# A change to a kernel

A Trainium2 kernel in raw Bass. Each change is traced through the code before it is run; then its result is given, and at the end why.

## The inputs

From the reference program:

~~~python
D_MODEL = 1024
BATCH = 1
SEQ = 256
DEPTH = 2
CHUNK = 64
Q_BLOCK = 128
N_MIXERS = 3
EPS = 1e-6
RET_HEADS = 4
RET_DK = D_MODEL
RET_DV = 2 * D_MODEL
RET_HK = RET_DK // RET_HEADS
RET_HV = RET_DV // RET_HEADS
RET_IN = 2 * RET_DK + 2 * RET_DV
ROPE_BASE = 10000.0
FOX_HEADS = 16
FOX_HD = 64
FOX_W = FOX_HEADS * FOX_HD
FOX_IN = 4 * FOX_W + FOX_HEADS
FOX_FORGET_BIAS = 2.0
GLA_HEADS = 4
GLA_DK = D_MODEL // 2
GLA_DV = D_MODEL
GLA_HK = GLA_DK // GLA_HEADS
GLA_HV = GLA_DV // GLA_HEADS
GLA_RANK = 16
GLA_TAU = 16.0
GLA_IN = 2 * GLA_DK + 2 * GLA_DV + GLA_RANK
MAX_POS_OFFSET = 100000
DEEPNORM_ALPHA = (2.0 * DEPTH) ** 0.25
DEEPNORM_BETA = (8.0 * DEPTH) ** -0.25
LN_EPS = 1e-5
NEG_INF = -1e30
CONV_KERNEL = 31
SHORT_KERNEL = 3
NSA_HEADS = 16
NSA_KV_HEADS = 4
NSA_GROUP = NSA_HEADS // NSA_KV_HEADS
HEAD_DIM = D_MODEL // NSA_HEADS
CMP_BLOCK = 32
CMP_STRIDE = 16
SLC_BLOCK = 64
SLC_TOP_N = 16
SLC_FORCED_LOCAL = 2
FORCE_BONUS = 1e4
WINDOW = 512
NSA_QBLK = 64
def setup_inputs(seed=0):
    out = dict(first_inputs(seed))
    for name, value in second_inputs(seed + 1).items():
        if name != "x":
            out[name + "_2"] = value
    return out
def setup_inputs(seed=0):
    import zlib
    import numpy as np
    out = dict(_drawn_inputs(seed))
    spreads = {}
    factors = {'norm_g': 3.479,
     'fox_b_f': 3.172,
     'fox_q_gain': 8.0,
     'fox_k_gain': 8.0,
     'final_g': 48.484,
     'conf_b_dw_2': 36.952,
     'conf_ln_g_2': 93.876,
     'conf_ln_b_2': 109.505}
    for name, (base, spread) in spreads.items():
        noise = np.random.default_rng([zlib.crc32(name.encode()), seed]).standard_normal(out[name].shape)
        drawn = base * np.exp(spread * noise) if base else spread * noise
        out[name] = __import__('jax').numpy.asarray(drawn.astype(out[name].dtype))
    for name, factor in factors.items():
        out[name] = (out[name] * factor).astype(out[name].dtype)
    return out
~~~

## The kernel

This version passes the check below. Parts that the changes do not touch are left out, as marked.

~~~python
from contextlib import ExitStack
import numpy as np
import concourse.bass as bass
from concourse import mybir
F32 = mybir.dt.float32
I32 = mybir.dt.int32
ACT = mybir.ActivationFunctionType
ALU = mybir.AluOpType
AX = mybir.AxisListType
P = 128
D = 1024
KB = D // P
T = 256
NT = T // P
# ... lines 15 to 29 left out
LN_EPS = 1e-5
ALPHA = float((2.0 * 2) ** 0.25)
BIG = 1e30
RING = 3
UNITS = 4
MOD_BUFS = 5
COLS = 512
ROWS = 4
# ... lines 38 to 60 left out
    half = RHK // 2
# ... lines 62 to 85 left out
CHUNK_AT = {key: n for n, key in enumerate(PLAN)}
PRE = len(PLAN)
# ... lines 88 to 139 left out
BANK_AT = {(name, i): n for n, (name, i, _) in enumerate(BANKS)}
# ... lines 141 to 150 left out
def unit_counted(u):
    name, i = PLAN[u // 2]
    if name in OUT_BANKS:
        return (name, i + 1) in CHUNK_AT or (u % 2 == 0 and (name, i) != ("ffn_down", FB // ROWS))
# ... lines 155 to 157 left out
def unit_bank(u):
    name, i = PLAN[u // 2]
    if name in OUT_BANKS:
# ... lines 161 to 168 stand in the diff
        def sb(name, shape, dt=F32):
            return ctx.enter_context(nc.sbuf_tensor(name, shape, dt))
        def sem(name):
            return ctx.enter_context(nc.semaphore(name))
        ring = sb("ring", [P, RING, ROWS * D])
        F32R = mybir.dt.float32r
        units_at = nc.sbuf_base
        units = sb("units", [P, UNITS, 2, ROWS * D // 2], F32R)
# ... lines 177 to 206 left out
        stats = sb("stats", [P, NT, 2, 6])
        meanvar = sb("meanvar", [P, NT, 2])
# ... lines 209 to 214 left out
        def region(at, *shape):
            n = int(np.prod(shape))
            v = R[:, at:at + n]
            if len(shape) == 2:
                return v.rearrange("p (a b) -> p a b", a=shape[0])
            if len(shape) == 3:
                return v.rearrange("p (a b c) -> p a b c", a=shape[0], b=shape[1])
            return v
# ... lines 223 to 229 left out
        xn = region(0, NT, D)
# ... lines 231 to 239 left out
        acc = region(12288, 3 * D)
        decay = region(12288, RH, T)
# ... lines 242 to 248 stand in the diff
        fq_tok, fk_tok = region(0, NT, D), region(2048, NT, D)
# ... lines 250 to 258 left out
        conf_n = region(4336, NT, D)
# ... lines 260 to 264 left out
        final_row = region(14336, D)
# ... lines 266 to 272 left out
        x5T = region(4096, KB, T)
# ... lines 274 to 286 left out
        weights_used = sem("weights_used")
# ... lines 288 to 298 left out
        rows_loaded = sem("rows_loaded")
        final_loaded = sem("final_loaded")
        decay_loaded = sem("decay_loaded")
        bank_filled = sem("bank_filled")
# ... lines 303 to 313 left out
        acc_clear = sem("acc_clear")
# ... lines 315 to 317 left out
        xn_ready = sem("xn_ready")
# ... lines 319 to 321 left out
        x_ready = sem("x_ready")
# ... lines 323 to 352 left out
        out_written = sem("out_written")
        vector_step = sem("vector_step")
# ... lines 355 to 373 left out
        def as_rows(flat, n):
            return flat.rearrange("p (r n) -> p r n", r=n)
# ... lines 376 to 381 left out
        def pre_load(n):
# ... lines 383 to 388 left out
            blocks = chunk_blocks(n)
            return as_rows(ring[:, s], ROWS)[:, 0:blocks, :], rows(ROW_SOURCES[name], ROWS * i, blocks)
        def unit_parts(n, half):
            size = ROWS * D // 2
            src = ring[:, n % RING, half * size:(half + 1) * size]
            dst = [units[:, (2 * n + half) % UNITS, i, :] for i in range(2)]
# ... lines 395 to 399 left out
        def used_units(n):
# ... lines 401 to 407 left out
            blocks = chunk_blocks(n)
# ... lines 409 to 422 left out
        def sweeps(eng, body, before=None):
# ... lines 424 to 435 left out
        block = ctx.enter_context(nc.Block())
        @block.sync
        def _(sp):
            def load_mod(n):
                k, half = n // 2, n % 2
                if n >= 2:
                    sp.wait_ge(mod_used, n - 1)
                sp.dma_start(mod_w[:, n % 2, :], t["mod_w"][1, k * P:(k + 1) * P, half * 1536:(half + 1) * 1536]
                             ).then_inc(mod_filled[n % 2], 16)
            for lo, src in ((V_C, t["c"]), (V_NORM, t["norm_g"]), (V_CB, t["conf_b_dw_2"]),
                            (V_CG, t["conf_ln_g_2"]), (V_CBETA, t["conf_ln_b_2"]),
                            (V_SC, t["sc_w_conv_2"][0]), (V_DW, t["conf_w_dw_2"][0])):
                sp.dma_start(vec_rows[lo:lo + src.shape[0], :], src).then_inc(vec_loaded, 16)
            sp.dma_start(const[:, :], t["const"]).then_inc(const_loaded, 16)
            for k in range(KB):
                if k >= MOD_BUFS:
                    sp.wait_ge(first_used, k - MOD_BUFS + 1)
                sp.dma_start(mod_first[:, k % MOD_BUFS, :], t["mod_w"][0, k * P:(k + 1) * P, :]
                             ).then_inc(first_filled[k % MOD_BUFS], 16)
            for n in range(PRE):
                if n >= RING:
                    sp.wait_ge(unit_ready, 2 * (n - RING) + 2)
                dst, src = pre_load(n)
                sp.dma_start(dst, src).then_inc(slot_filled[n % RING], 16)
# ... lines 460 to 462 left out
            def expert(e, q, more, number):
                for j in range(PER_EXPERT):
                    sp.wait_ge(unit_ready, e * (2 * PER_EXPERT) + 2 * (PRE + j - RING) + 2)
                    if j < 2 * PAIRS:
                        w = t["moe_w_gate_2"] if j % 2 == 0 else t["moe_w_up_2"]
                        src = w[0].rearrange("e (k p) n -> e p k n", p=P)[
                            bass.ds(e - number * NE, 1), :, :, (j // 2) * COLS:(j // 2 + 1) * COLS]
                        dst = as_cols(ring[:, (PRE + j) % RING], KB)
                    else:
                        r = (j - 2 * PAIRS) * ROWS
                        src = t["moe_w_down_2"][0].rearrange("e (r p) n -> e p r n", p=P)[
                            bass.ds(e - number * NE, 1), :, r:r + ROWS, :]
# ... lines 475 to 483 stand in the diff
            def take_bank(name, i):
                n = BANK_AT[name, i]
                if n >= NBANK:
                    who, count = emptied_by(n - NBANK)
                    pe.wait_ge(emptied[who], count)
                return psum[:, n % NBANK, :]
            def wait_emptied(name, i):
                who, count = emptied_by(BANK_AT[name, i])
                pe.wait_ge(emptied[who], count)
            def unit(n, half, view):
                pe.wait_ge(unit_ready, 2 * n + half + 1)
                return [view(units[:, (2 * n + half) % UNITS, i, :]) for i in range(2)]
            def product(dst, left, right, first, last):
# ... lines 497 to 512 stand in the diff
                for half in range(2):
                    w = unit(n, half, lambda a: as_cols(a, 4))
                    for tt in range(NT):
                        for k in range(4):
                            kk = 4 * half + k
                            left = [xr[:, h, kk, tt * P:(tt + 1) * P] for h in range(2)]
                            last = product(banks[tt], left, [a[:, k, :] for a in w], kk == 0, kk == KB - 1)
                        if half == 1:
                            last.then_inc(bank_filled, 1)
                    if half == 0:
                        last.then_inc(weights_used, 1)
            def feature_chunk(name, i):
                n = CHUNK_AT[name, i]
                w = [unit(n, half, lambda a: as_cols(a, 4)) for half in range(2)]
                for g in range(chunk_width(n) // (2 * P)):
                    b = take_bank(name, 2 * i + g)
                    for j in range(2):
                        c = slice((2 * g + j) * P, (2 * g + j + 1) * P)
                        for k in range(KB):
                            last = product(b[:, j * T:(j + 1) * T], [a[:, k % 4, c] for a in w[k // 4]],
                                           [xr[:, h, k, :] for h in range(2)], k == 0, k == KB - 1)
# ... lines 534 to 551 stand in the diff
            for k in range(KB):
                last = nc.tensor.transpose(b[:, k * NVEC:(k + 1) * NVEC], vec_rows[:, k * P:(k + 1) * P],
                                           ident[0:NVEC, 0:NVEC])
            last.then_inc(bank_filled, 1)
            def modulation_columns(i):
# ... lines 557 to 560 left out
                b = take_bank("mod_cols", i)
                for m in range(2 * KB):
                    last = mm(b[:, m:m + 1], acc[:, m * P:(m + 1) * P], ones[:, 0:1], start=True, stop=True)
                last.then_inc(bank_filled, 1)
            def modulation_gate(i):
                for half in range(2):
                    b = take_bank("mod_gate", 2 * i + half)
# ... lines 568 to 575 stand in the diff
                for c in range(2):
                    feature_chunk(name, c)
# ... lines 578 to 583 left out
            def ret_scores(h):
                b = take_bank("ret_s", h)
# ... lines 586 to 589 left out
                last.then_inc(bank_filled, 1)
# ... lines 591 to 593 left out
            for h in range(RH):
# ... lines 595 to 598 left out
                b = take_bank("ret_o", 2 * h)
                mm(b, p[:, 0:P], rv[:, 0, cols_h], start=True, stop=True).then_inc(bank_filled, 1)
                b = take_bank("ret_o", 2 * h + 1)
                mm(b, p[:, P:2 * P], rv[:, 0, cols_h], start=True, stop=False)
                mm(b, p[:, 2 * P:3 * P], rv[:, 1, cols_h], start=False, stop=True).then_inc(bank_filled, 1)
            for h in range(RH):
                pe.wait_ge(ret_u_ready, 2 * (h + 1))
                for g in range(2 * h, 2 * h + 2):
                    b = take_bank("ret_uT", g)
# ... lines 608 to 610 left out
                                                       rg[:, tt, (2 * g + j) * P:(2 * g + j + 1) * P], ident)
                    last.then_inc(bank_filled, 1)
# ... lines 613 to 620 stand in the diff
            for tt in range(NT):
                for k in range(KB):
# ... lines 623 to 625 left out
            last.then_inc(bank_filled, 1)
# ... lines 627 to 634 left out
            b = take_bank("fox_cum", 0)
# ... lines 636 to 640 left out
            mm(b[0:FH, 2 * P:3 * P], logf[:, 1, :], tri, start=False, stop=True).then_inc(bank_filled, 1)
# ... lines 642 to 645 left out
            def fox_scores(h):
# ... lines 647 to 653 left out
                last.then_inc(bank_filled, 1)
            def fox_turn(h):
                b = take_bank("fox_pT", h)
# ... lines 657 to 659 left out
                last.then_inc(bank_filled, 1)
            def fox_read(pair):
                b = take_bank("fox_o", pair)
# ... lines 663 to 668 left out
                last.then_inc(bank_filled, 1)
            wait_emptied("fox_kT", 3)
            for i in range(FH + 3):
# ... lines 672 to 674 left out
                    fox_turn(i - 2)
                if i >= 4 and i % 2 == 0:
# ... lines 677 to 684 stand in the diff
                feature_chunk("conf_a", c)
            wait_emptied("conf_a", 3)
            for k8 in range(CONV_BY_VECTOR, KB):
                b = take_bank("conf_taps", k8)
# ... lines 689 to 694 left out
                last.then_inc(bank_filled, 1)
            for g in range(4):
                tt, half = g // 2, g % 2
                b = take_bank("conf_cT", g)
                pe.wait_ge(conv_ready, 4 if half == 0 else CONV_BY_VECTOR)
                if half == 1:
                    wait_emptied("conf_taps", KB - 1)
# ... lines 702 to 729 stand in the diff
                for k in range(KB):
                    last = mm(b[:, tt * NE:(tt + 1) * NE], x5T[:, k, tt * P:(tt + 1) * P], w_router[:, k, :],
                              start=(k == 0), stop=(k == KB - 1))
            last.then_inc(bank_filled, 1)
            chosen = rt[:, 9]
            pe.wait_ge(mask_ready, 1)
            b = take_bank("rank", 0)
# ... lines 737 to 740 left out
            mm(b[:, 2 * NE:3 * NE], ones, chosen[:, 1, :], start=False, stop=True).then_inc(bank_filled, 1)
# ... lines 742 to 754 left out
            def wide_product(e, q, j):
# ... lines 756 to 759 left out
                for half in range(2):
# ... lines 761 to 764 left out
                    last.then_inc(weights_used if half == 0 else gu_filled, 1)
            def expert(e, q, more, number):
# ... lines 767 to 786 left out
                for k in range(EB):
# ... lines 788 to 801 left out
                    if k % 2 == 1 and k < EB - 1:
                        last.then_inc(weights_used, 1)
# ... lines 804 to 819 left out
        def _(act):
# ... lines 821 to 829 left out
            def bank(name, i):
                n = BANK_AT[name, i]
                act.wait_ge(bank_filled, n + 1)
# ... lines 833 to 835 left out
            def wait_emptied(name, i):
                who, count = emptied_by(BANK_AT[name, i])
                act.wait_ge(emptied[who], count)
            split = [0]
            def highs_until(n):
                for m in range(split[0], n + 1):
                    act.wait_ge(slot_filled[m % RING], 16 * (m // RING + 1))
                    parts = used_units(m)
                    for half, narrow in parts:
                        if 2 * m + half >= UNITS:
                            act.wait_ge(*released(2 * m + half - UNITS))
                        src, dst = unit_parts(m, half)
                        if narrow:
# ... lines 849 to 856 stand in the diff
            def high_affine(name):
# ... lines 858 to 864 left out
            def high_in(name, dst, n=4):
                for g in range(n):
                    nc.scalar.copy(dst[:, 2 * g:2 * g + 2, :], pairs(bank(name, g))).then_inc(bank_high, 1)
            act.wait_ge(x_loaded, 16)
            square_rows(xn)
# ... lines 870 to 873 left out
            act.wait_ge(ang_ready, 1)
# ... lines 875 to 883 stand in the diff
            wait_emptied("ret_k", RH - 1)
            for c in range(4):
# ... lines 886 to 888 left out
                highs_until(CHUNK_AT["ret_v", c] + 2)
            act.wait_ge(mod_used, 2 * KB)
            for c in range(4):
# ... lines 892 to 895 left out
                    act.dma_start(decay, t["decay"].rearrange("p (h n) -> p h n", h=RH)).then_inc(decay_loaded, 16)
# ... lines 897 to 904 stand in the diff
                for c in range(2):
# ... lines 906 to 912 left out
                    highs_until(CHUNK_AT[name, c] + 2)
# ... lines 914 to 918 left out
            for c in range(2):
# ... lines 920 to 922 left out
                highs_until(CHUNK_AT["fox_v", c] + 2)
            for c in range(2):
# ... lines 925 to 927 left out
                highs_until(CHUNK_AT["fox_g", c] + 2)
            for i in range(FH + 2):
                if i < FH:
                    act.wait_ge(logits_ready, i + 1)
                    if i >= 2:
                        act.wait_ge(bank_filled, BANK_AT["fox_pT", i - 2] + 1)
# ... lines 934 to 937 left out
                if i >= 2:
                    h = i - 2
                    if h >= 4:
# ... lines 941 to 953 stand in the diff
                at = V_DW + n % TAPS
# ... lines 955 to 959 left out
            high_in("x2T", xr[:, 0])
            highs_until(CHUNK_AT["fox_out", 1] + 2)
            for c in range(2):
# ... lines 963 to 965 left out
                highs_until(CHUNK_AT["conf_g", c] + 2)
                highs_until(CHUNK_AT["conf_a", c] + 2)
# ... lines 968 to 971 left out
            for n in range(DIAGS, DIAG_COUNT):
                before = n - DIAGS
                if before % TAPS == TAPS - 1:
                    act.wait_ge(bank_filled, BANK_AT["conf_taps", CONV_BY_VECTOR + before // TAPS] + 1)
# ... lines 976 to 982 left out
            for g in range(4):
                b = pairs(bank("conf_nT", g))
# ... lines 985 to 991 left out
                last.then_inc(emptied["A"], 1)
# ... lines 993 to 999 stand in the diff
                for i in range(2 * c, min(2 * c + 2, FB // 2)):
# ... lines 1001 to 1004 left out
                highs_until(CHUNK_AT["ffn_gate", c] + 2)
                highs_until(CHUNK_AT["ffn_up", c] + 2)
# ... lines 1007 to 1013 stand in the diff
            for c in range(2):
                for i in range(2):
                    nc.scalar.copy(sc_c[:, c, 2 * i:2 * i + 2, :], pairs(bank("sc_c", 2 * c + i))
                                   ).then_inc(emptied["A"], 1)
# ... lines 1018 to 1024 stand in the diff
            act.wait_ge(lg_ready, 1)
            nc.scalar.activation(rt[:, 11, :, 0], rt[:, 10, :, 0], ACT.Exp).then_inc(lg_exp, 1)
            act.wait_ge(emptied["D"], ALL_EMPTIED["D"])
            act.dma_start(out_g, t["ln_ffn_g_2"][1:2, :].to_broadcast([P, D])).then_inc(rows_loaded, 16)
            act.dma_start(out_b, t["ln_ffn_b_2"][1:2, :].to_broadcast([P, D])).then_inc(rows_loaded, 16)
# ... lines 1030 to 1072 left out
        def _(pool):
# ... lines 1074 to 1076 left out
            for n, name in enumerate(ROOTS):
                if name in ("rms0", "ret0"):
                    i = int(name == "ret0")
                    if i == 0:
                        pool.wait_ge(acc_clear, i + 1)
                        pool.dma_start(acc[0:1, :], t["mod_b"][i:i + 1, :]).then_inc(acc_seeded, 16)
# ... lines 1083 to 1086 left out
                if name == "rms0":
                    pool.wait_ge(acc_clear, 2)
                    pool.dma_start(acc[0:1, :], t["mod_b"][1:2, :]).then_inc(acc_seeded, 16)
        @block.vector
        def _(dve):
            v = nc.vector
            steps = [0]
            def step(ins):
                steps[0] += 1
                ins.then_inc(vector_step, 1)
                dve.wait_ge(vector_step, steps[0])
            def bank(name, i):
                n = BANK_AT[name, i]
                dve.wait_ge(bank_filled, n + 1)
# ... lines 1101 to 1103 left out
            def wait_emptied(name, i):
                who, count = emptied_by(BANK_AT[name, i])
                dve.wait_ge(emptied[who], count)
# ... lines 1107 to 1109 left out
            def lows_until(n):
                for m in range(split[0], n + 1):
                    parts = used_units(m)
                    for half, narrow in parts:
                        dve.wait_ge(unit_high, 2 * m + half + 3 - len(parts))
                        src, dst = unit_parts(m, half)
                        if narrow:
                            src, dst = narrow(src), [narrow(d) for d in dst]
                        low(dst[1], src, dst[0]).then_inc(unit_ready, 3 - len(parts))
                split[0] = max(split[0], n + 1)
# ... lines 1120 to 1125 left out
            def ask_root(name, src, scale, eps):
                n = ROOTS.index(name)
                w = ROOT_WIDTH.get(name, NT)
                v.tensor_scalar(root_in[:, n % 2, 0:w], src, scale, eps, ALU.mult, ALU.add).then_inc(root_asked, 1)
            def root(name):
                n = ROOTS.index(name)
                dve.wait_ge(root_ready, n + 1)
                return root_out[:, n % 2, :]
            def angles():
# ... lines 1135 to 1139 left out
                step(v.tensor_scalar(ang[:, 2, :], ang[:, 1, :], float(1 / (2 * np.pi)), magic, ALU.mult, ALU.add))
                step(v.tensor_scalar(ang[:, 2, :], ang[:, 2, :], magic, None, ALU.subtract))
# ... lines 1142 to 1144 left out
                for c in (c1, c2, c3):
                    step(v.scalar_tensor_tensor(ang[:, 1, :], ang[:, 2, :], -c, ang[:, 1, :], ALU.mult, ALU.add))
                top = 3.1415925
                step(v.tensor_scalar(ang[:, 4, :], ang[:, 1, :], float(np.pi / 2), None, ALU.add))
                step(v.tensor_scalar(ang[:, 5, :], ang[:, 4, :], float(np.pi), float(-2 * np.pi), ALU.is_gt, ALU.mult))
# ... lines 1150 to 1159 stand in the diff
                    dve.wait_ge(c_ready, 1)
                else:
                    dve.wait_ge(first_used, k)
                dve.wait_ge(first_filled[k % MOD_BUFS], 16 * (k // MOD_BUFS + 1))
                v.scalar_tensor_tensor(acc, mod_first[:, k % MOD_BUFS, :], c_act[:, k:k + 1], acc, ALU.mult, ALU.add
                                       ).then_inc(first_used, 1)
            def modulation(n):
# ... lines 1167 to 1170 left out
                a = acc[:, half * 1536:(half + 1) * 1536]
                if n >= 2:
                    dve.wait_ge(mod_used, n - 1)
                v.scalar_tensor_tensor(a, mod_w[:, half, :], c_act[:, k:k + 1], a, ALU.mult, ALU.add
                                       ).then_inc(mod_used, 1)
            def normalise(name, n, dst):
                dve.wait_ge(sumsq_ready, n)
# ... lines 1178 to 1185 stand in the diff
                v.tensor_copy(in_shift[:, :], b[:, 0:KB]).then_inc(emptied["D"], 1)
                wait_emptied("mod_cols", i)
            def low_affine(name):
                for g in range(4):
# ... lines 1190 to 1192 left out
                    for j in range(2):
                        k = 2 * g + j
                        last = v.tensor_scalar(a[:, j, :], b[:, j, :], in_scale[:, k:k + 1], in_shift[:, k:k + 1],
                                               ALU.mult, ALU.add)
# ... lines 1197 to 1203 left out
            def gated_residual(name):
                for i in range(4):
                    xi = x[:, i // 2, (i % 2) * 512:(i % 2 + 1) * 512]
# ... lines 1207 to 1213 stand in the diff
            for k in range(KB):
                modulation_first(k)
# ... lines 1216 to 1226 stand in the diff
                    b = pairs(bank(name, h))
                    c2 = cos.unsqueeze(1).to_broadcast([P, 2, T])
# ... lines 1229 to 1231 left out
                    v.tensor_tensor(dst[:, 2 * h, :], rot[:, 0, 0, :], rot[:, 1, 1, :], ALU.subtract)
                    v.tensor_tensor(dst[:, 2 * h + 1, :], rot[:, 1, 0, :], rot[:, 0, 1, :], ALU.add
                                    ).then_inc(emptied["D"], 1)
                    wait_emptied(name, h)
                    if h % 2 == 1:
                        n = CHUNK_AT[name, h // 2]
                        lows_until(n + 2)
                        for m in mod_steps(n):
                            modulation(m)
            for c in range(4):
                n = CHUNK_AT["ret_v", c]
                lows_until(n + 2)
# ... lines 1244 to 1249 left out
            def ret_decay(h):
# ... lines 1251 to 1253 left out
                if h >= 2:
                    dve.wait_ge(bank_filled, BANK_AT["ret_o", 2 * (h - 2) + 1] + 1)
# ... lines 1256 to 1260 left out
            for h in range(RH):
# ... lines 1262 to 1272 left out
                for tt in range(NT):
                    v.tensor_scalar(half_rows[:, tt, :], b[tt], meanvar[:, tt, 0:1], r[:, tt:tt + 1],
                                    ALU.subtract, ALU.mult).then_inc(emptied["D"], 1)
# ... lines 1276 to 1293 left out
            v.tensor_tensor(f3, f3, b[:, :, 1, :], ALU.add).then_inc(emptied["D"], 1)
# ... lines 1295 to 1298 left out
            def unit_heads(name, key, dst, s):
                for i in range(4):
# ... lines 1301 to 1304 left out
                    v.tensor_reduce(head_sq[:, n % 2, :], fsq[:, n % 2, :].rearrange("p (h d) -> p h d", d=FD),
                                    AX.X, ALU.add).then_inc(fox_sq_used, 1)
# ... lines 1307 to 1316 left out
            v.scalar_tensor_tensor(logf[:, :, :].rearrange("p t h -> p (t h)"), f, 0.0, logf_t[:, 1, :],
                                   ALU.min, ALU.subtract).then_inc(logf_ready, 1)
# ... lines 1319 to 1331 left out
            for i in range(FH + 3):
# ... lines 1333 to 1353 left out
                if i >= 4 and i % 2 == 0:
                    g = (i - 4) // 2
                    u = fgT[:, g, :]
                    step(v.tensor_tensor(u, bank("fox_o", g)[:, 0:T], u, ALU.mult))
                    step(v.tensor_copy(fuT[0][:, g, :], u))
                    low(fuT[1][:, g, :], u, fuT[0][:, g, :]).then_inc(emptied["D"], 1)
            lows_until(CHUNK_AT["fox_out", 1] + 1)
            gated_residual("fox_y")
            dve.wait_ge(sumsq_ready, 3)
            ask_root("final", sumsq[:, :], 1.0, RMS_EPS)
# ... lines 1364 to 1372 stand in the diff
            v.tensor_scalar(vec[:, :, V_DW:V_DW + TAPS], vec[:, :, V_DW:V_DW + TAPS], 0.5, None, ALU.mult
# ... lines 1374 to 1376 left out
            def tap(i, k):
                if k == 0:
                    ins = v.tensor_scalar(conv[:, i, :], u_pad[:, i, 0:T], vec[:, i, V_DW:V_DW + 1],
                                          vec[:, i, V_CB:V_CB + 1], ALU.mult, ALU.add)
                else:
                    dve.wait_ge(vector_step, chain[i])
                    ins = v.scalar_tensor_tensor(conv[:, i, :], u_pad[:, i, k:k + T], vec[:, i, V_DW + k:V_DW + k + 1],
                                                 conv[:, i, :], ALU.mult, ALU.add)
# ... lines 1385 to 1391 left out
            for c in range(2):
                lows_until(CHUNK_AT["conf_g", c] + 2)
                for g in range(2 * c, 2 * c + 2):
                    wait_emptied("conf_g", g)
                    v.scalar_tensor_tensor(u_pad[:, 2 * g:2 * g + 2, TAPS - 1:], half_gate[:, c, 2 * (g % 2):2 * (g % 2) + 2, :],
                                           1.0, pairs(bank("conf_a", g)), ALU.add, ALU.mult).then_inc(emptied["D"], 1)
# ... lines 1398 to 1416 left out
            ask_root("conf", meanvar[:, :, 1], 1.0, LN_EPS)
            r = root("conf")
            for tt in range(NT):
                for half in range(2):
                    v.tensor_scalar(conf_n[:, tt, half * 512:(half + 1) * 512], bank("conf_cT", 2 * tt + half),
                                    meanvar[:, tt, 0:1], r[:, tt:tt + 1], ALU.subtract, ALU.mult
# ... lines 1423 to 1427 left out
            lows_until(CHUNK_AT["conf_out", 1] + 1)
            def layer_norm(name, n, y, z, g_row=rows_gb[:, 0, :], b_row=rows_gb[:, 1, :]):
                for tt in range(NT):
                    for half in range(2):
                        hs = slice(half * 512, (half + 1) * 512)
                        src, tell = y(tt, half)
                        ins = v.scalar_tensor_tensor(z[:, tt, hs], x[:, tt, hs], ALPHA, src, ALU.mult, ALU.add)
                        if tell is None:
                            step(ins)
                        else:
# ... lines 1438 to 1459 stand in the diff
                    return bank(name, i), (emptied["D"], emptied_by(BANK_AT[name, i])[1])
                return y
            layer_norm("mix0", 1, from_banks("conf_y"), region(8448, NT, D))
            low_in("x3T", xr_parts)
            lows_until(CHUNK_AT["conf_out", 1] + 2)
            for c in range(6):
                lows_until(CHUNK_AT["ffn_gate", c] + 2)
# ... lines 1467 to 1474 left out
                lows_until(CHUNK_AT["ffn_up", c] + 2)
            lows_until(CHUNK_AT["ffn_down", 5] + 1)
            layer_norm("ffn0", 2, from_banks("ffn_y"), region(0, NT, D))
            low_in("x4T", xr_parts)
            lows_until(CHUNK_AT["ffn_down", 5] + 2)
# ... lines 1480 to 1521 left out
            v.tensor_tensor(rt[:, CH], rt[:, OH1], rt[:, OH2], ALU.add).then_inc(mask_ready, 1)
            v.tensor_tensor(rt[:, DIF, :, 0], rt[:, E, :, 0], rt[:, M, :, 0], ALU.subtract).then_inc(lg_ready, 1)
# ... lines 1524 to 1548 left out
            def low_unit(e, q, j):
                for half in range(2):
                    dve.wait_ge(unit_high, e * (2 * PER_EXPERT) + 2 * (PRE + j) + half + 1)
                    dst, src = expert_unit_parts(q, j, half, 1)
                    low(dst, src, expert_unit_parts(q, j, half, 0)[0]).then_inc(unit_ready, 1)
# ... lines 1554 to 1603 left out
            def start_second():
                v.tensor_scalar(slot_of[:, :, :], slot_of[:, :, :], float(P), None, ALU.subtract).then_inc(over_done, 1)
# ... lines 1606 to 1637 left out
~~~

## The check

Each version is built for the chip and then run in the instruction-level simulator with its race detector on. The run must end, and the outputs must be finite and agree with the reference within bounds. A version can fail by a data race, a semaphore race, a deadlock, NaN or inf, wrong values, a read of memory that it has not written, or a refusal by the build. The simulator fills memory that was never written with NaN and refuses most reads of bytes that still belong to an earlier tile.

## Change 1, to the kernel above

~~~diff
--- before.py
+++ after.py
@@ -161,8 +161,10 @@
         return BANK_AT[OUT_BANKS[name], 3]
     return BANK_AT[name, min(2 * i + 1, FB // 2 - 1) if name.startswith("ffn") else 2 * i + 1]
 ROOTS = (["rms0"] + [f"ret{h}" for h in range(RH)] + ["rms1"] + [f"fq{i}" for i in range(4)]
-         + [f"fk{i}" for i in range(4)] + ["final", "conf", "mix0", "ffn0", "mix1", "out"])
-ROOT_WIDTH = {**{f"fq{i}": 8 for i in range(4)}, **{f"fk{i}": 8 for i in range(4)}}
+         + [f"fk{i}" for i in range(4)] + ["final", "conf"]
+         + [f"{name}{tt}" for name in ("mix0_", "ffn0_", "mix1_", "out_") for tt in range(NT)])
+ROOT_WIDTH = {**{f"fq{i}": 8 for i in range(4)}, **{f"fk{i}": 8 for i in range(4)},
+              **{name: 1 for name in ROOTS if "_" in name}}
 def build(nc, t, out):
     ctx = ExitStack()
     with ctx:
@@ -242,7 +244,7 @@
         dec_p = region(13312, 2, 3 * P)
         half_rows = X[:, :].rearrange("p (a b) -> p a b", a=2)
         ruT = split_region(0, RV // P, T)
-        y_tmp = region(8192, 2, 512)
+        y_tmp = region(10240, 2, 512)
         wf = region(7424, KB, FH)
         ncumT = X[0:FH, 0:T]
         xn1 = region(8192, NT, D)
@@ -475,9 +477,10 @@
                         dst = as_rows(ring[:, (PRE + j) % RING], ROWS)
                     sp.dma_start(dst, src.rearrange("o p k n -> (o p) k n")).then_inc(slot_filled[(PRE + j) % RING], 16)
             sweeps(sp, expert)
-            sp.wait_ge(x_ready, 5)
-            sp.dma_start(out[0].rearrange("(t p) d -> p t d", p=P), x[:, :, :]).then_inc(out_written, 16)
-            sp.wait_ge(out_written, 16)
+            for tt in range(NT):
+                sp.wait_ge(x_ready, 4 * NT + tt + 1)
+                sp.dma_start(out[0, tt * P:(tt + 1) * P, :], x[:, tt, :]).then_inc(out_written, 16)
+            sp.wait_ge(out_written, NT * 16)
         @block.tensor
         def _(pe):
             mm = nc.tensor.matmul
@@ -497,16 +500,17 @@
                 mm(dst, left[0], right[0], start=first, stop=False)
                 mm(dst, left[0], right[1], start=False, stop=False)
                 return mm(dst, left[1], right[0], start=False, stop=last)
-            def transpose_in(name, src, n=4):
-                for g in range(n):
-                    b = take_bank(name, g)
-                    for j in range(2):
-                        for tt in range(NT):
-                            last = nc.tensor.transpose(b[:, j * T + tt * P:j * T + (tt + 1) * P],
+            def transpose_in(name, src, ready=None):
+                banks = [take_bank(name, g) for g in range(4)]
+                for tt in range(NT):
+                    if ready is not None:
+                        ready(tt)
+                    for g in range(4):
+                        for j in range(2):
+                            last = nc.tensor.transpose(banks[g][:, j * T + tt * P:j * T + (tt + 1) * P],
                                                        src[:, tt, (2 * g + j) * P:(2 * g + j + 1) * P], ident)
-                    last.then_inc(bank_filled, 1)
-            def both(a, *index):
-                return [a[:, i][index] for i in range(2)]
+                        if tt == NT - 1:
+                            last.then_inc(bank_filled, 1)
             def token_chunk(name, i):
                 n = CHUNK_AT[name, i]
                 banks = [take_bank(name, NT * i + tt) for tt in range(NT)]
@@ -534,18 +538,28 @@
                     last.then_inc(bank_filled, 1)
             def out_product(name, src, blocks):
                 banks = [take_bank(OUT_BANKS[name], i) for i in range(4)]
-                for k in range(blocks):
-                    n, half = CHUNK_AT[name, k // ROWS], k % ROWS // 2
+                def block(k, tt, w):
+                    for c in range(2):
+                        last = product(banks[2 * tt + c], [a[:, k, tt * P:(tt + 1) * P] for a in src],
+                                       [a[:, k % 2, c * 512:(c + 1) * 512] for a in w], k == 0, k == blocks - 1)
+                        if k == blocks - 1:
+                            last.then_inc(bank_filled, 1)
+                    return last
+                def weights(k):
+                    return unit(CHUNK_AT[name, k // ROWS], k % ROWS // 2, lambda a: as_rows(a, 2))
+                for k in range(blocks - 4):
                     if k % 2 == 0:
-                        w = unit(n, half, lambda a: as_rows(a, 2))
+                        w = weights(k)
                     for tt in range(NT):
-                        for c in range(2):
-                            last = product(banks[2 * tt + c], [a[:, k, tt * P:(tt + 1) * P] for a in src],
-                                           [a[:, k % 2, c * 512:(c + 1) * 512] for a in w], k == 0, k == blocks - 1)
-                            if k == blocks - 1:
-                                last.then_inc(bank_filled, 1)
-                    if k % 2 == 1 and k < blocks - 1:
+                        last = block(k, tt, w)
+                    if k % 2 == 1:
                         last.then_inc(weights_used, 1)
+                w = [weights(blocks - 4), weights(blocks - 2)]
+                for tt in range(NT):
+                    for k in range(blocks - 4, blocks):
+                        last = block(k, tt, w[(k - blocks + 4) // 2])
+                        if tt == NT - 1 and k == blocks - 3:
+                            last.then_inc(weights_used, 1)
             pe.wait_ge(const_loaded, 16)
             pe.wait_ge(vec_loaded, 7 * 16)
             b = take_bank("vecs", 0)
@@ -568,8 +582,7 @@
                     mm(b, ones, acc[:, 2 * D + half * 512:2 * D + (half + 1) * 512], start=True, stop=True
                        ).then_inc(bank_filled, 1)
             modulation_columns(0)
-            pe.wait_ge(xn_ready, 1)
-            transpose_in("x0T", xn)
+            transpose_in("x0T", xn, lambda tt: pe.wait_ge(xn_ready, tt + 1))
             modulation_gate(0)
             wait_emptied("x0T", 3)
             for name in ("ret_q", "ret_k"):
@@ -613,8 +626,7 @@
             wait_emptied("ret_uT", 7)
             out_product("ret_out", ruT, RV // P)
             modulation_gate(1)
-            pe.wait_ge(xn_ready, 2)
-            transpose_in("x1T", xn1)
+            transpose_in("x1T", xn1, lambda tt: pe.wait_ge(xn_ready, NT + tt + 1))
             wait_emptied("x1T", 3)
             b = take_bank("fox_f", 0)
             pe.wait_ge(wf_ready, 2)
@@ -677,8 +689,7 @@
                     fox_read((i - 4) // 2)
             wait_emptied("fox_o", KB - 1)
             out_product("fox_out", fuT, KB)
-            pe.wait_ge(x_ready, 1)
-            transpose_in("x2T", x)
+            transpose_in("x2T", x, lambda tt: pe.wait_ge(x_ready, tt + 1))
             wait_emptied("x2T", 3)
             for c in range(2):
                 feature_chunk("conf_g", c)
@@ -702,28 +713,24 @@
                 for j in range(4):
                     last = nc.tensor.transpose(b[:, j * P:(j + 1) * P], conv[:, 4 * half + j, tt * P:(tt + 1) * P], ident)
                 last.then_inc(bank_filled, 1)
-            wait_emptied("conf_cT", 3)
-            transpose_in("conf_nT", conf_n)
+            transpose_in("conf_nT", conf_n, lambda tt: wait_emptied("conf_cT", 2 * tt + 1))
             pe.wait_ge(conf_low, 4)
             out_product("conf_out", conf_uT, KB)
-            pe.wait_ge(x_ready, 2)
-            transpose_in("x3T", x)
+            transpose_in("x3T", x, lambda tt: pe.wait_ge(x_ready, NT + tt + 1))
             wait_emptied("x3T", 3)
             for c in range(6):
                 feature_chunk("ffn_gate", c)
                 feature_chunk("ffn_up", c)
             pe.wait_ge(ffn_low, FB // 2)
             out_product("ffn_down", ffn_h, FB)
-            pe.wait_ge(x_ready, 3)
-            transpose_in("x4T", x)
+            transpose_in("x4T", x, lambda tt: pe.wait_ge(x_ready, NT * 2 + tt + 1))
             wait_emptied("x4T", 3)
             for c in range(2):
                 for name in ("sc_c", "sc_h", "sc_b"):
                     feature_chunk(name, c)
             pe.wait_ge(sc_low, 4)
             out_product("sc_out", sc_uT, KB)
-            pe.wait_ge(x_ready, 4)
-            transpose_in("x5T", x)
+            transpose_in("x5T", x, lambda tt: pe.wait_ge(x_ready, NT * 3 + tt + 1))
             wait_emptied("x5T", 3)
             b = take_bank("route", 0)
             for tt in range(NT):
@@ -849,8 +856,10 @@
                             src, dst = narrow(src), [narrow(d) for d in dst]
                         nc.scalar.copy(dst[0], src).then_inc(unit_high, 3 - len(parts))
                 split[0] = max(split[0], n + 1)
-            def square_rows(junk):
+            def square_rows(junk, ready=None):
                 for tt in range(NT):
+                    if ready is not None:
+                        ready(tt)
                     last = nc.scalar.activation(junk[:, tt, :], x[:, tt, :], ACT.Square, scale=float(D) ** -0.5,
                                                 accum_out=sumsq[:, tt:tt + 1])
                 last.then_inc(sumsq_ready, 1)
@@ -875,9 +884,10 @@
             nc.scalar.activation(cos, ang[:, 4, :], ACT.Sin)
             nc.scalar.activation(sin, ang[:, 3, :], ACT.Sin).then_inc(trig_ready, 1)
             act.wait_ge(first_used, KB)
-            highs_until(1)
+            highs_until(0)
             wait_emptied("mod_cols", 0)
             high_affine("x0T")
+            highs_until(1)
             for name in ("ret_q", "ret_k"):
                 for c in range(2):
                     highs_until(CHUNK_AT[name, c] + 2)
@@ -897,8 +907,7 @@
                 highs_until(CHUNK_AT["ret_g", c] + 2)
             high_in("ret_uT", ruT[0], 8)
             highs_until(CHUNK_AT["ret_out", 3] + 1)
-            wait_emptied("ret_y", 3)
-            square_rows(xn1)
+            square_rows(xn1, lambda tt: wait_emptied("ret_y", 2 * tt + 1))
             high_affine("x1T")
             highs_until(CHUNK_AT["ret_out", 3] + 2)
             for s, name in enumerate(("fox_q", "fox_k")):
@@ -941,13 +950,13 @@
                         act.wait_ge(bank_filled, BANK_AT["fox_o", (h - 4) // 2] + 1)
                     nc.scalar.copy(probT[:, h % 4, :], bank("fox_pT", h)[:, 0:3 * P]).then_inc(emptied["A"], 1)
             highs_until(CHUNK_AT["fox_out", 1] + 1)
-            wait_emptied("fox_y", 3)
+            wait_emptied("fox_o", KB - 1)
             act.dma_start(final_row, t["final_g"].to_broadcast([P, D])).then_inc(final_loaded, 16)
-            square_rows(xn1)
+            square_rows(xn1, lambda tt: wait_emptied("fox_y", 2 * tt + 1))
             def load_rows(g, b):
                 act.dma_start(rows_gb[:, 0, :], g.to_broadcast([P, D])).then_inc(rows_loaded, 16)
                 act.dma_start(rows_gb[:, 1, :], b.to_broadcast([P, D])).then_inc(rows_loaded, 16)
-            act.wait_ge(x_ready, 1)
+            act.wait_ge(x_ready, NT)
             load_rows(t["ln_mix_g_2"][0:1, :], t["ln_mix_b_2"][0:1, :])
             DIAG_COUNT = (KB - CONV_BY_VECTOR) * TAPS
             def diagonal(n):
@@ -993,7 +1002,7 @@
                 wait_emptied("conf_nT", g)
                 nc.scalar.copy(conf_uT[0][:, 2 * g:2 * g + 2, :], tmp).then_inc(conf_high, 1)
             highs_until(CHUNK_AT["conf_out", 1] + 1)
-            act.wait_ge(x_ready, 2)
+            act.wait_ge(x_ready, NT * 2)
             high_in("x3T", xr[:, 0])
             highs_until(CHUNK_AT["conf_out", 1] + 2)
             for c in range(6):
@@ -1007,7 +1016,7 @@
             wait_emptied("ffn_up", FB // 2 - 1)
             load_rows(t["ln_ffn_g_2"][0:1, :], t["ln_ffn_b_2"][0:1, :])
             highs_until(CHUNK_AT["ffn_down", 5] + 1)
-            act.wait_ge(x_ready, 3)
+            act.wait_ge(x_ready, NT * 3)
             load_rows(t["ln_mix_g_2"][1:2, :], t["ln_mix_b_2"][1:2, :])
             high_in("x4T", xr[:, 0])
             highs_until(CHUNK_AT["ffn_down", 5] + 2)
@@ -1018,7 +1027,7 @@
                 for name in ("sc_c", "sc_h", "sc_b"):
                     highs_until(CHUNK_AT[name, c] + 2)
             highs_until(CHUNK_AT["sc_out", 1] + 1)
-            act.wait_ge(x_ready, 4)
+            act.wait_ge(x_ready, NT * 4)
             for g in range(4):
                 nc.scalar.copy(x5T[:, 2 * g:2 * g + 2, :], pairs(bank("x5T", g))).then_inc(emptied["A"], 1)
             highs_until(CHUNK_AT["sc_out", 1] + 2)
@@ -1150,10 +1159,9 @@
                 step(v.tensor_tensor(ang[:, 5, :], ang[:, 5, :], ang[:, 4, :], ALU.add))
                 step(v.tensor_scalar(ang[:, 4, :], ang[:, 5, :], top, -top, ALU.min, ALU.max))
                 v.tensor_scalar(ang[:, 3, :], ang[:, 1, :], top, -top, ALU.min, ALU.max).then_inc(ang_ready, 1)
+            v.memset(acc, 0.0).then_inc(acc_clear, 1)
             v.tensor_copy(vec[:, :, :].rearrange("p k n -> p (k n)"), bank("vecs", 0)[:, 0:KB * NVEC]
                           ).then_inc(emptied["D"], 1)
-            def clear_acc():
-                v.memset(acc, 0.0).then_inc(acc_clear, 1)
             def modulation_first(k):
                 if k == 0:
                     dve.wait_ge(acc_seeded, 16)
@@ -1178,8 +1186,7 @@
                 ask_root(name, sumsq[:, :], 1.0, RMS_EPS)
                 r = root(name)
                 for tt in range(NT):
-                    last = v.tensor_scalar(dst[:, tt, :], x[:, tt, :], r[:, tt:tt + 1], None, ALU.mult)
-                last.then_inc(xn_ready, 1)
+                    v.tensor_scalar(dst[:, tt, :], x[:, tt, :], r[:, tt:tt + 1], None, ALU.mult).then_inc(xn_ready, 1)
             def input_affine(i):
                 b = bank("mod_cols", i)
                 v.scalar_tensor_tensor(in_scale[:, :], b[:, KB:2 * KB], 1.0, vec[:, :, V_NORM + i], ALU.add, ALU.mult)
@@ -1207,7 +1214,6 @@
                     step(v.tensor_tensor(y_tmp[:, i % 2, :], bank(name, i), gate[:, (i % 2) * 512:(i % 2 + 1) * 512],
                                          ALU.mult))
                     v.tensor_tensor(xi, xi, y_tmp[:, i % 2, :], ALU.add).then_inc(emptied["D"], 1)
-            clear_acc()
             wait_emptied("vecs", 0)
             normalise("rms0", 1, xn)
             angles()
@@ -1216,11 +1222,12 @@
             dve.wait_ge(wf_ready, 1)
             v.tensor_tensor(wf_r[:, :, FH:2 * FH], wf[:, :, :], wf_r[:, :, 0:FH].bitcast(F32), ALU.subtract
                             ).then_inc(wf_ready, 1)
+            lows_until(0)
             input_affine(0)
             low_affine("x0T")
             lows_until(1)
             gate_row(0)
-            clear_acc()
+            v.memset(acc, 0.0).then_inc(acc_clear, 1)
             dve.wait_ge(trig_ready, 1)
             for name, dst in (("ret_q", rq), ("ret_k", rk)):
                 for h in range(RH):
@@ -1364,9 +1371,9 @@
             r = root("final")
             dve.wait_ge(final_loaded, 16)
             for tt in range(NT):
-                last = v.scalar_tensor_tensor(x[:, tt, :], x[:, tt, :], r[:, tt:tt + 1], final_row, ALU.mult, ALU.mult)
-            last.then_inc(x_ready, 1)
-            dve.wait_ge(x_ready, 1)
+                v.scalar_tensor_tensor(x[:, tt, :], x[:, tt, :], r[:, tt:tt + 1], final_row, ALU.mult, ALU.mult
+                                       ).then_inc(x_ready, 1)
+            dve.wait_ge(x_ready, NT)
             low_in("x2T", xr_parts)
             lows_until(CHUNK_AT["fox_out", 1] + 2)
             step(v.memset(u_pad[:, :, 0:TAPS - 1], 0.0))
@@ -1438,22 +1445,15 @@
                             ins.then_inc(tell[0], 1)
                             dve.wait_ge(tell[0], tell[1])
                         last = v.bn_stats(stats[:, tt, half, :], z[:, tt, hs])
-                step(last)
-                for tt in range(NT):
-                    last = v.bn_aggr(meanvar[:, tt, :], stats[:, tt, :, :].rearrange("p a b -> p (a b)"))
-                step(last)
-                ask_root(name, meanvar[:, :, 1], 1.0, LN_EPS)
-                r = root(name)
-                for tt in range(NT):
-                    step(v.tensor_scalar(z[:, tt, :], z[:, tt, :], meanvar[:, tt, 0:1], r[:, tt:tt + 1],
-                                         ALU.subtract, ALU.mult))
-                dve.wait_ge(rows_loaded, 32 * n)
-                for tt in range(NT):
-                    step(v.tensor_tensor(z[:, tt, :], z[:, tt, :], g_row, ALU.mult))
-                for tt in range(NT):
-                    last = v.tensor_tensor(x[:, tt, :], z[:, tt, :], b_row, ALU.add)
-                last.then_inc(x_ready, 1)
-                dve.wait_ge(x_ready, n + 1)
+                    step(last)
+                    step(v.bn_aggr(meanvar[:, tt, :], stats[:, tt, :, :].rearrange("p a b -> p (a b)")))
+                    ask_root(f"{name}_{tt}", meanvar[:, tt, 1:2], 1.0, LN_EPS)
+                    if tt == 0:
+                        dve.wait_ge(rows_loaded, 32 * n)
+                    step(v.scalar_tensor_tensor(z[:, tt, :], z[:, tt, :], meanvar[:, tt, 0:1], g_row, ALU.subtract, ALU.mult))
+                    r = root(f"{name}_{tt}")
+                    v.scalar_tensor_tensor(x[:, tt, :], z[:, tt, :], r[:, 0:1], b_row, ALU.mult, ALU.add).then_inc(x_ready, 1)
+                dve.wait_ge(x_ready, NT * (n + 1))
             def from_banks(name):
                 def y(tt, half):
                     i = 2 * tt + half
~~~

### Trace

1. Hunks in order.
 - `ROOTS` and `ROOT_WIDTH`: four layer-norm roots become eight, of width 1.
 - `y_tmp` moves from 8192 to 10240 in R.
 - SP writes the output in two row halves on `x_ready` 9 and 10.
 - `transpose_in` takes four banks first and runs tt outermost; `both` is removed.
 - `out_product` runs its last four blocks with tt outermost.
 - PE waits become per tt for x0T to x5T and conf_nT.
 - `square_rows` gets a wait per tt. `highs_until(0)`/`lows_until(0)` come first, with unit 1 later. The `final_row` DMA waits on fox_o 7.
 - ACT waits on `x_ready` are scaled by NT.
 - The first memset of `acc` moves ahead of the vecs copy; the helper goes away.
 - `normalise`, final and `layer_norm` increment per tt; `layer_norm` is refactored.

2. Roots. ROOTS is bound before `ROOT_WIDTH` filters on "_", and only the eight new names contain it. `ask_root` writes `root_in[:, n % 2, 0:1]` from `meanvar[:, tt, 1:2]`, both [P,1]. Can slot n % 2 be overwritten while `r` is read? mix0_0 and mix0_1 take different slots. The next use of mix0_0's slot is ffn0_0, after `dve.wait_ge(x_ready, NT * (n + 1))`. `root_in` is protected because `root` waits for `root_ready` n+1 before the next ask. This closes. The Pool body that computes the root is left out; the printed loop still enumerates ROOTS.

3. `x_ready` counts. Final gives 1, 2; mix0 (n=1) gives 3, 4; ffn0 5, 6; mix1 7, 8; out 9, 10. PE waits for x3T are NT+tt+1 = 3, 4; x4T 5, 6; x5T 7, 8. ACT waits 2, 4, 6, 8. DVE waits 2(n+1) = 4, 6, 8, 10. SP waits 9, 10, then `out_written` 32 from two DMAs of 16. All agree, and DVE makes every printed increment. `xn_ready` is 1, 2 for x0T and NT+1, NT+2 for x1T, matching one increment per row half.

4. `layer_norm` arithmetic. First z = (z - mean) * g, then x = z * r + b, which equals ((z - mean) * r) * g + b. The row z is stepped before the last instruction reads it. Are `stats` settled before `bn_aggr`? `step(last)` waits on the second `bn_stats` of that tt. The first half's `bn_stats` is followed by another Vector op and then by that semaphore wait on the same in-order engine, so it has finished. `bn_aggr` is stepped before `ask_root` and before the scalar read of mean. The Trainium skill warns that a [P,1] statistic used as a scalar without a semaphore is read stale; here a semaphore stands between. `rows_loaded` is awaited at tt = 0 before `g_row` is read, and `b_row` came in the same 32. The rows are rewritten only after `x_ready` 2n+2 or later events, after both `b_row` reads.

5. `transpose_in`. Can taking four banks early deadlock? x0T banks have n < NBANK (vecs, mod_cols, then x0T), so nothing is awaited. By issue order, x1T 0..3 come 8 after ret_uT 6, 7 and ret_y 0, 1. DVE empties the latter in `gated_residual` with gate 0 already made, which needs nothing from x1T. x2T stands 8 after fox_pT 14, fox_o 6, fox_pT 15 and fox_o 7, already emptied. x3T stands 8 after conf_nT, which ACT copies before conf_out can start. Four live banks fit in eight. Increments still come in bank order, on the last transpose of each bank at tt = 1. Each transpose covers its own column range of its bank, so a later one clearing written bits loses no data.

6. conf_nT: for tt = 0 the wait is conf_cT 1, meaning `conf_n[:, 0]` halves 0 and 1 are written; for tt = 1 it is conf_cT 3. The counts follow DVE order 2*tt+half. Closed.

7. `out_product`, blocks = 8. The loop covers k = 0..3 with `weights_used` at k = 1, 3. The tail increments at k == 5 on tt = 1. Three increments as before, the third after both row halves have read that unit. `bank_filled` fires at k = 7 for banks 0, 1, 2, 3 in order. Each bank still accumulates k = 0..7 with `first` only at k = 0; the two interleaved column halves lie in different banks.

8. Does holding two units deadlock? The held units are 2n and 2n+1, distinct of UNITS = 4. ACT's `highs_until(n + 1)` fills 2n+2 and 2n+3, needing release of 2n-2 and 2n-1, which are k = 0..3 and inside the loop. For ret_out with 16 blocks the loop reaches k = 11, the same relation. For ffn_down the printed special case and six chunks fit 22 blocks: nine increments at k = 1..17, then one at k = 19, ten as before. Held units are chunk 4 half 1 and chunk 5 half 0, neighbours in the ring. ACT then waits for k = 19 at tt = 1 before sc_c's second unit; the PE tail needs only units made earlier, so it gets there. DVE waits behind ACT, but PE in the tail waits on DVE only for those units made earlier.

9. Start order. ACT makes unit 0, then waits for mod_cols emptied; DVE does `lows_until(0)`, `input_affine(0)`, then `low_affine`. ACT's `high_affine` follows `input_affine`, and `highs_until(1)` feeds `lows_until(1)`. There is no cycle. The `first_used` wait of KB still precedes unit 0.

10. `y_tmp` against early squaring. ACT writes `xn1[:, 0]` at 8192..9216 once ret_y 1 is emptied, while DVE still uses `y_tmp`. The old place would collide; the new one is 10240..11264, past `xn1` (ends 10240) and below `acc` (12288). `ruT` ends at 2*16*256 = 8192, so PE's tail reads stay clear of both. For fox_y the place of `fuT` is left out, so whether 10240 is free there cannot be seen. The x rows 0 read by ACT are complete, as the emptied increment sits on the residual add.

11. `final_row` at 14336..15360 is loaded after fox_o 7. `modulation_gate(1)` read that part of `acc` long before. Attention tiles are finished by that point; only `fuT` stays live, and its address is left out.

12. The longer PE tail. DVE may write z[:, 0] while PE reads tt = 1 for blocks 4..7, where formerly only the last block was pending. For mix0 z is 8448..10496 and for ffn0 0..2048; the homes of `conf_uT`, `ffn_h` and `sc_uT` are left out. An overlap with the blocks that the tail still reads would be a race, but no printed line shows one.

13. The first memset of `acc` no longer follows `bank("vecs", 0)`. If `vec_rows` shared 12288..15360 this would race, but its allocation is left out. The second memset stays behind `gate_row(0)`, and Pool's wait for `acc_clear` 2 matches. The removed `both` has no printed caller.

14. Weighing. Counts, banks, unit releases and statistics ordering all close. The riskiest new access is ACT's write of `xn1[:, 0]` during the residual, closed by `y_tmp = region(10240, 2, 512)` together with `wait_emptied("ret_y", 2 * tt + 1)`. What remains is possible aliasing with left-out regions, which would show as a data race. The forecast is a pass.

Verdict before the run: it passes the check (chance of passing: 77 in 100).

### Result

The version passed the check.

## Why change 1 passed

A near version failed with a data race:

~~~text
RaceCondition: Single-core race (core 0)
WRITE(R_51) without proper synchronization with prior op WRITE(R_51) which is Activation instruction #82, but this WRITE is only synchronized with Activation instructions through #81.
Prior Instruction I-11857 : ACT Activation wait:S[bank_emptied_by_vector]>=39 out=[dt.float32@R_51_set+8192:[[15360, 128], [1, 1024]], dt.float32@sumsq_set:[[2, 128], [1, 1]]] in=[dt.float32@x_set:[[2048, 128], [1, 1024]], 0, 0.03125, 0] func=ActivationFunctionType.Square 
[cut]
~~~

From that version to this one:

~~~diff
--- before.py
+++ after.py
@@ -245,5 +245,5 @@
         half_rows = X[:, :].rearrange("p (a b) -> p a b", a=2)
         ruT = split_region(0, RV // P, T)
-        y_tmp = region(8192, 2, 512)
+        y_tmp = region(10240, 2, 512)
         wf = region(7424, KB, FH)
         ncumT = X[0:FH, 0:T]
@@ -690,5 +690,5 @@
             wait_emptied("fox_o", KB - 1)
             out_product("fox_out", fuT, KB)
-            transpose_in("x2T", x, lambda tt: pe.wait_ge(x_ready, NT * 0 + tt + 1))
+            transpose_in("x2T", x, lambda tt: pe.wait_ge(x_ready, tt + 1))
             wait_emptied("x2T", 3)
             for c in range(2):
@@ -717,5 +717,5 @@
             pe.wait_ge(conf_low, 4)
             out_product("conf_out", conf_uT, KB)
-            transpose_in("x3T", x, lambda tt: pe.wait_ge(x_ready, NT * 1 + tt + 1))
+            transpose_in("x3T", x, lambda tt: pe.wait_ge(x_ready, NT + tt + 1))
             wait_emptied("x3T", 3)
             for c in range(6):
@@ -957,5 +957,5 @@
                 act.dma_start(rows_gb[:, 0, :], g.to_broadcast([P, D])).then_inc(rows_loaded, 16)
                 act.dma_start(rows_gb[:, 1, :], b.to_broadcast([P, D])).then_inc(rows_loaded, 16)
-            act.wait_ge(x_ready, NT * 1)
+            act.wait_ge(x_ready, NT)
             load_rows(t["ln_mix_g_2"][0:1, :], t["ln_mix_b_2"][0:1, :])
             DIAG_COUNT = (KB - CONV_BY_VECTOR) * TAPS
~~~

The riskiest place is the earlier squaring. `square_rows(xn1, lambda tt: wait_emptied("ret_y", 2 * tt + 1))` lets ACT write its Square output into `xn1[:, 0]`, R columns 8192 to 9216, once two of the four residual quarters are done. `gated_residual` still has quarters 2 and 3 to pass through `y_tmp[:, i % 2, :]`, and nothing makes Vector wait for that Square.

At the near version's `y_tmp = region(8192, 2, 512)`, those quarters write 8192 to 8704 and 8704 to 9216, both inside `xn1[:, 0]`. Its message names exactly that earlier write: I-11857, a Square to `R_51_set+8192`, width 1024, after `bank_emptied_by_vector` 39. The other WRITE is cut; it is likely the Vector write of `y_tmp` for i = 2. The wait for `bank_emptied_by_vector` 39 in the message is the one for ret_y 1, so the site is `ret_y`; `fox_y` uses the same pair of ranges.

With `y_tmp = region(10240, 2, 512)` the scratch covers 10240 to 11264, past the end of `xn1` at 10240 and below `acc` at 12288. The kernel before the change kept the old place safe with `wait_emptied("ret_y", 3)` and `wait_emptied("fox_y", 3)`, which let ACT start only after all four quarters.

The deciding rule, from the message: a write overlapping another engine's write must be synchronized with it.

The trace in hindsight. The forecast was right. Step 10 decided it: it gave both ranges, said "The old place would collide", and the near version's message bears that out. Steps 1 and 9 misname one thing: `highs_until(0)` and `lows_until(0)` make chunk 0, that is units 0 and 1, and the later `highs_until(1)` makes chunk 1, units 2 and 3, because the argument counts chunks and each chunk has up to two units. Their conclusion, that the start order has no cycle, stands. 

Recounted: `x_ready` runs to 10; `out_product` with 8 blocks gives three `weights_used` increments, with 22 blocks ten; `xn1` ends at 10240 and `y_tmp` at 11264.

Steps 10 to 13 rested partly on left-out lines: the homes of `fuT`, `conf_uT`, `ffn_h`, `sc_uT` and `vec_rows`. Step 2 left the root's computation open, and step 5 used a bank list that is not printed. The pass settles these doubts for the simulator's check only; no run on a chip is shown.

To carry over. When a wait for all quarters of a loop is split so that another engine starts at half, compare the range it writes with every scratch buffer the remaining trips still use.
